# Two-layer transformer trunk with latent attention, gated linear attention and squared-ReLU MLPs

A Trainium2 kernel in Tile, and a series of changes to it. Each change is traced through the code, then its result is given.

The kernel keeps the activations feature-major in `xT` and runs a latent-attention layer, a gated-linear-attention layer and an MLP after each, with the last MLP ending in the final norm. Most large products run on `PE` from operands split into a high and a low part, so `mm3` and its relatives issue three matmuls per product. Each MLP walks the hidden dimension in eight blocks of 512; `step` multiplies one block down by quadrants with seven products, adds them to `S11`, `S12`, `S21`, `SU` and `S5`, and forms the next block's hidden values. Weights stream through the `wraw` and `comb` tiles by DMA, some summed in flight by accumulating `POOL` transfers. Tracked reads and writes, tile slots and a few explicit order calls decide what runs before what.

## The inputs

The reference program's inputs, by name, type and shape:

~~~text
x: float32 [1, 512, 1024]
positions: int32 [1, 512]
norm_mix: float32 [2, 1024]
norm_mlp: float32 [2, 1024]
mla_w_in: float32 [1, 1024, 704]
mla_q_norm: float32 [1, 384]
mla_w_uq: float32 [1, 384, 1536]
mla_kv_norm: float32 [1, 256]
mla_w_ukv: float32 [1, 256, 2048]
mla_w_o: float32 [1, 1024, 1024]
gla_w_in: float32 [1, 1024, 3088]
gla_w_gk_up: float32 [1, 16, 512]
gla_b_gk: float32 [1, 512]
gla_g_norm: float32 [1, 256]
gla_w_o: float32 [1, 1024, 1024]
mlp_w_up: float32 [2, 1024, 4096]
mlp_w_down: float32 [2, 4096, 1024]
final_norm: float32 [1024]
~~~

## The kernel

This version passes the check below. Parts that the changes do not touch are left out, as marked.

~~~python
from contextlib import ExitStack, nullcontext
from fractions import Fraction
import numpy as np
import concourse.bass as bass
import concourse.tile as tile
from concourse import mybir
from concourse._compat import with_exitstack
from concourse.masks import make_identity
F32 = mybir.dt.float32
F32R = mybir.dt.float32r
BF16 = mybir.dt.bfloat16
I32 = mybir.dt.int32
AF = mybir.ActivationFunctionType
ALU = mybir.AluOpType
AX = mybir.AxisListType
P = 128
D = 1024
S = 512
NT = S // P
ND = D // P
FF = 4096
FB = 512
TH = S // 2
MH = 8
NOPE = 128
ROPE = 64
VD = 128
QL = 384
KL = 256
GH = 4
DK = 512
HV = 256
RANK = 16
EPS = 1e-6
PACE = 1.27
Q_PART = 0.75
SCALE = (Q_PART / (NOPE + ROPE)) ** 0.5
GSCALE = 1.0 / 16.0
NEG = -1.0e30
MAGIC = 12582912.0
GAINS = ["norm_mix", "norm_mlp", "mla_q_norm", "mla_kv_norm", "gla_b_gk", "final_norm", "gla_g_norm"]
GAIN_COL = {"mix": 0, "mlp": 16, "qn": 32, "kvn": 35, "bgk": 37, "fin": 41, "gn": 49}
N_GAIN = 51
@with_exitstack
def trunk_kernel(ctx: ExitStack, tc: tile.TileContext, t_in: dict, out: bass.AP):
    nc = tc.nc
    PE, ACT, DVE, POOL, SP = nc.tensor, nc.scalar, nc.vector, nc.gpsimd, nc.sync
    const = ctx.enter_context(tc.tile_pool(name="const", bufs=1))
    sb = ctx.enter_context(tc.tile_pool(name="sb", bufs=1))
    count = [0]
    def uname(s):
        count[0] += 1
        return f"{s}_{count[0]}"
    BANKS = {False: {"a": 2, "b": 3, "c": 3}, True: {"b": 3, "c": 1}, "quad": {"u": 4}}
    psum = {}
    def psum_layout(paired):
        if psum:
            psum["es"].close()
        es = psum["es"] = ExitStack()
        psum["pool"] = es.enter_context(
            tc.tile_pool(name=uname("psum"), bufs=1, space=bass.MemoryType.PSUM, reuse_waits="tile")
        )
        psum["banks"] = BANKS[paired]
    def bank(tag):
        return psum["pool"].tile([P, 512], F32, tag=f"ps_{tag}", bufs=psum["banks"][tag], name=uname("ps"))
    def two_banks(tag):
        return psum["pool"].tile([P, 1024], F32, tag=f"ps_{tag}", bufs=1, name=uname("ps2"))
    def split_banks(tag):
        t = two_banks(tag)
        return [t[:, :512], t[:, 512:]]
    ctx.callback(lambda: psum["es"].close())
    psum_layout(False)
    def tmp(shape=(P, 512), dt=F32):
        return sb.tile(list(shape), dt, tag="tmp", bufs=6, name=uname("tmp"))
    SLOT_AT, SLOT_AT_FAR, KEEP_AT = 56, 32, 32
    slots = {}
    def slot_layout(at, bufs=16):
# ... lines 78 to 81 left out
        slots["pool"] = es.enter_context(tc.tile_pool(name=uname("slots"), bufs=1, reuse_waits="tile"))
        if at:
            slots["pool"].tile([P, at], F32, tag="gap", name=uname("gap"))
    ctx.callback(lambda: slots["es"].close())
    slot_layout(SLOT_AT)
    def slot(tag):
        return slots["pool"].tile([P, S], F32R, tag=f"set_{tag}", bufs=slots["bufs"], name=uname("set"))
    X_AT = 44
    both_room = []
    def both_parts(i, at=0):
        if not both_room:
            both_room.append(sb.tile([P, 16 * S + 64], F32R, tag="set_A", bufs=1, name="set"))
        o = at + i * 2 * S
        return both_room[0][:, o : o + 2 * S].rearrange("p (a t) -> p a t", a=2)
    def f(ap):
        return ap.bitcast(F32)
    def split(src, hi, lo, hi_eng=ACT, lo_eng=DVE, order=lambda i: i):
        if hi_eng is ACT:
            order(ACT.activation(hi, src, AF.Copy))
        else:
            hi_eng.tensor_copy(hi, src)
        lo_eng.tensor_tensor(lo, src, f(hi), ALU.subtract)
    def mm3(psum, w, x, start, stop):
        wh, wl = w
        xh, xl = x
        PE.matmul(psum, wh, xh, start=start, stop=False)
        PE.matmul(psum, wh, xl, start=False, stop=False)
        PE.matmul(psum, wl, xh, start=False, stop=stop)
    table = [None]
    def exp_set():
        table[0] = tc.keep_in_program_order(ACT.preload_act_table_set("natural_log_exp_and_others"))
    def act_e(*a, **k):
        with tc.issue_after(table[0].ins):
            return ACT.activation(*a, **k)
    ident = const.tile([P, P], F32, name="ident")
    make_identity(nc, ident)
    def tr(psum, src):
        PE.transpose(psum, src, ident[: src.shape[0], : src.shape[0]])
    def load(src, a, n):
        raw = sb.tile([P, a, n], F32, tag="wraw", bufs=2, name=uname("wraw"))
        SP.dma_start(raw, src)
        return raw
    W_ROOM, W_AT = 1152, 128
    AT_UP = (124, 60)
    def room_for(tag, a, n, at=W_AT):
        t = sb.tile([P, W_ROOM], F32R, tag=tag, bufs=4, name=uname(tag))
        return t[:, at : at + a * n].rearrange("p (a n) -> p a n", a=a)
    def piece(raw, a, n, order=lambda i: i, at=(W_AT, W_AT)):
        hi = room_for("wh", a, n, at[0])
        lo = room_for("wl", a, n, at[1])
        split(raw, hi, lo, order=order)
        return hi, lo
    def cut(pair, *idx):
        return tuple(t[idx] for t in pair)
    rope_es = ExitStack()
    rk = rope_es.enter_context(tc.tile_pool(name="rope_keep", bufs=1, reuse_waits="tile"))
    gains = const.tile([P, N_GAIN + NT + 32], F32, name="gains")
    pos_i = gains[:, N_GAIN : N_GAIN + NT].bitcast(I32)
    invf = gains[:, N_GAIN + NT :]
    xall = const.tile([P, ND, S], F32, name="xT")
    xT = [xall[:, j] for j in range(ND)]
    x_in = t_in["x"].rearrange("(j p) t -> p j t", p=P)
    def load_x(q, j):
        q.dma_start(xall[:, j], x_in[:, j])
    eps_t = const.tile([P, 1], F32, name="eps_t")
    DVE.memset(eps_t, EPS)
    one_t = const.tile([P, 1], F32, name="one_t")
    DVE.memset(one_t, 1.0)
    ones_r = const.tile([P, P], F32R, name="ones128")
    ones128 = f(ones_r)
    DVE.memset(ones128, 1.0)
    ident_b = rk.tile([P, P], BF16, name="ident_b")
    DVE.tensor_copy(ident_b, ident)
    causal = rk.tile([P, P], BF16, name="causal")
    DVE.memset(causal, 0.0)
    POOL.affine_select(causal, causal, [[-1, P]], ALU.is_ge, NEG, base=0, channel_multiplier=1)
    def inv_tile(n, pool):
        t = pool.tile([P, P], F32R, name=f"inv{n}")
        DVE.memset(f(t), 1.0 / n)
        return t
    inv_dr = inv_tile(D, const)
    inv_d = f(inv_dr)
    RB = 32
    row_eps = rk.tile([3 * RB, 1], F32, name="row_eps")
    row_mix = rk.tile([3 * RB, 1], F32, name="row_mix")
# ... lines 167 to 169 left out
    def row_weights(name, r, v):
        t = rk.tile([P, 3 * RB], F32R, name=name)
# ... lines 172 to 176 left out
    def gcol(name, j):
        c = GAIN_COL[name] + j
        return gains[:, c : c + 1]
# ... lines 180 to 190 left out
    def parts_of(acc, room):
        parts = room(), room()
        split(acc, *parts)
        return parts
    class Norm:
# ... lines 196 to 203 left out
        def square(self, src):
            if self.seen == 0:
                self.acc = sb.tile([P, S], F32, tag="acc", bufs=2, name=uname("acc"))
                i = ACT.activation(self.acc, src, AF.Square)
            else:
                s = tmp()
                i = ACT.activation(s, src, AF.Square)
                DVE.tensor_tensor(self.acc, self.acc, s, ALU.add)
            self.seen += 1
            if self.seen == self.n:
                self.close()
            return i
        def scaled(self, j, src, order=lambda i: i):
            parts = self.parts[j] = both_parts(j, X_AT if self.g == "mlp" else 0)
            hi, lo = parts[:, 0], parts[:, 1]
            g = gcol(self.g, self.g0 + j)
            self.copies[j] = order(ACT.activation(hi, src, AF.Copy, scale=g))
            DVE.scalar_tensor_tensor(lo, src, g, f(hi), ALU.mult, ALU.subtract)
            self.out[j] = (hi, lo)
        def add(self, j, src):
            self.scaled(j, src)
            self.square(src)
        def close(self):
            self.sums = parts_of(self.acc, self.room)
        def finish(self, tag="c"):
            m = bank(tag)
            for i in range(2):
                PE.matmul(m, self.inv, self.sums[i], start=i == 0, stop=i == 1)
            r = sb.tile([P, S], F32, tag="rstd", bufs=2, name=uname("rstd"))
            rsqrt(r, m, S)
            self.rstd = r
            return r
    def sm(n):
        return sb.tile([P, n], F32, tag="sm", bufs=10, name=uname("sm"))
    def small_rstd(ms, n, scale):
# ... lines 239 to 248 left out
        r = sb.tile([P, n], F32, tag="srstd", bufs=4, name=uname("srstd"))
# ... lines 250 to 253 left out
    def rope_turns():
        sh = (P, NT, 32)
        es = ExitStack()
        rp = es.enter_context(tc.tile_pool(name="rope", bufs=1, reuse_waits="tile"))
        def tmp(shape, dt=F32):
            return rp.tile(list(shape), dt, tag="rope", bufs=8, name=uname("rope"))
# ... lines 260 to 293 left out
        r = rk.tile([P, 2, NT, 32], F32, name="rope_turns")
# ... lines 295 to 301 left out
    def rope_tables(r, rx):
        tabs = rk.tile([P, 2, NT, 32], F32, name="rope_tabs")
        tc.keep_in_program_order(ACT.activation(tabs, r, AF.Sin, scale=2.0 * float(np.pi)))
        exp_set()
        tabs_q = rk.tile([P, 2, NT, 32], F32, name="rope_tabs_q")
        DVE.tensor_scalar(tabs_q, tabs, SCALE, None, ALU.mult)
        DVE.tensor_tensor(tabs, tabs, rx.unsqueeze(1).unsqueeze(3).to_broadcast([P, 2, NT, 32]), ALU.mult)
        return tabs[:, 0], tabs[:, 1], tabs_q[:, 0], tabs_q[:, 1]
    def a_type(psum, w, x, start=True, stop=True, cols=slice(None)):
        nk = len(x)
        for k in range(nk):
            mm3(psum, cut(w, slice(None), k, cols), x[k], start and k == 0, stop and k == nk - 1)
    def a_pair(psums, w, nrm, tag="c"):
        for k in range(ND):
            if k == 5:
                nrm.finish(tag)
            for j in range(2):
                mm3(psums[j], cut(w[j], slice(None), k), nrm.out[k], k == 0, k == ND - 1)
    def col_chunk(w2d, c0, n):
        return load(w2d[:, c0 : c0 + n].rearrange("(k p) n -> p k n", p=P), w2d.shape[0] // P, n)
    def mla(layer, nrm, first, pools):
        w_in = t_in["mla_w_in"][layer]
        w_uq = t_in["mla_w_uq"][layer].rearrange("(k p) (h c) -> p k h c", p=P, h=MH)
        w_ukv = t_in["mla_w_ukv"][layer].rearrange("(k p) (h c) -> p k h c", p=P, h=MH)
        X = nrm.out
        (es, keep), (pre, pp) = pools
        keep.tile([P, KEEP_AT], F32, tag="gap", name="gap_keep")
        def latent(psum, g, hi, lo, acc):
            ACT.activation(hi, psum, AF.Copy, scale=g)
            sq = tmp() if acc else f(slot("B"))
            ACT.activation(sq, psum, AF.Square)
# ... lines 333 to 339 left out
        CKV, CVL, CQ = [], [], []
        def latent_q(psum):
            j = len(CQ)
            hi, lo = (keep.tile([P, S], F32R, tag=f"cq{j}{x}", name=f"cq{j}{x}") for x in "hl")
            CQ.append(latent(psum, gcol("qn", 3 * layer + j), hi, lo, q_sq))
        pkv = [bank("a"), bank("a")]
        for k in range(ND):
# ... lines 347 to 351 left out
        KH = ND // 2
        raw = sb.tile([P, ND, 256], F32, tag="wraw", bufs=2, name=uname("wraw"))
        wq = []
        for h in range(2):
            ks = slice(h * KH, (h + 1) * KH)
            SP.dma_start(raw[:, ks], w_in[:, :256].rearrange("(k p) n -> p k n", p=P)[:, ks])
            wq.append(piece(raw[:, ks], KH, 256))
        for j in range(2):
            p = bank("c")
            for k in range(ND):
                mm3(p, cut(wq[k // KH], slice(None), k % KH, slice(j * P, (j + 1) * P)), X[k], k == 0, k == ND - 1)
            if j == 0:
                for i in range(2):
                    CVL.append(latent(pkv[i], gcol("kvn", 2 * layer + i), slot("B"), slot("B"), kv_sq))
                with tc.issue_after(nrm.copies[-1].ins):
                    for i in range(ND):
                        nrm.square(xT[i])
                kv_sums = parts_of(kv_sq[0], lambda: slot("B"))
            latent_q(p)
        raw = col_chunk(w_in, 256, P)
        w = piece(raw, ND, P)
        p = bank("b")
        a_type(p, w, X)
        latent_q(p)
        q_sums = parts_of(q_sq[0], lambda: slot("B"))
        raw = col_chunk(w_in, QL + KL, ROPE)
        wr = room_for("wh", ND, 2 * ROPE).rearrange("p k (a b) -> p k a b", a=2)
        ACT.activation(wr[:, :, 1, :], raw, AF.Copy)
        DVE.tensor_tensor(wr[:, :, 0, :], raw, f(wr[:, :, 1, :]), ALU.subtract)
# ... lines 381 to 385 left out
        kr = pp.tile([P, S], F32, tag="kr", name="kr")
# ... lines 387 to 394 left out
        part = tmp((3 * RB, S))
        ACT.activation(part, mean_x, AF.Copy, scale=row_mix)
        means = tmp((3 * RB, S))
        DVE.tensor_tensor(means, mean_l, part, ALU.add)
        rows = sb.tile([3 * RB, S], F32, tag="rstd", bufs=2, name=uname("rstd"))
        rsqrt(rows, means, S, row_eps)
        raw = sb.tile([P, 2, MH, VD], F32, tag="wraw", bufs=2, name="wraw_v")
# ... lines 402 to 404 left out
        V = [[None, None] for _ in range(NT)]
        VP = []
        def evac_v(t, hf, p):
            r = cols[:, t, 0:1]
            if t == NT - 1:
                V[t][hf] = keep.tile([P, 512], F32, tag=f"v{hf}", name=f"v{hf}")
# ... lines 411 to 417 left out
        for t in range(NT):
            tk = slice(t * P, (t + 1) * P)
            for hf in range(2):
# ... lines 421 to 423 left out
                if (t, hf) == (1, 1):
# ... lines 425 to 427 left out
                    cols = rk.tile([P, NT, 3], F32, name="cols")
# ... lines 429 to 436 left out
            if t == 1:
                r_kv = sb.tile([P, S], F32, tag="rstd", bufs=2, name=uname("rstd"))
                for i in range(P // RB):
                    SP.dma_start(r_kv[i * RB : (i + 1) * RB], rows[:RB])
                for j in range(2):
                    y = tmp()
                    DVE.scalar_tensor_tensor(y, pkv[j], gcol("kvn", 2 * layer + j), r_kv, ALU.mult, ALU.mult)
                    hi, lo = (keep.tile([P, S], F32R, tag=f"ckv{j}{x}", name=f"ckv{j}{x}") for x in "hl")
# ... lines 445 to 455 left out
        raw = sb.tile([P, 3, MH, ROPE], F32, tag="wraw", bufs=2, name="wraw_qr")
# ... lines 457 to 472 left out
        def project(h, tag="a"):
            if h % 4 == 0:
                raw = sb.tile([P, 3, 4, NOPE], F32, tag="wraw", bufs=2, name=uname("wraw_qn"))
# ... lines 476 to 478 left out
                raw = sb.tile([P, 2, 4, NOPE], F32, tag="wraw", bufs=2, name=uname("wraw_kn"))
# ... lines 480 to 488 left out
            for name, w, c, X_ in (("q", wn["p"], (h % 2) * P, CQ), ("k", wk["p"], (h % 4) * P, CKV)):
# ... lines 490 to 492 left out
                full = keep.tile([P, P], F32, tag=name + "f", bufs=2, name=uname(name + "f"))
                hi, lo = (keep.tile([P, S - c0], F32R, tag=name + x, bufs=2, name=uname(name + x)) for x in "hl")
# ... lines 495 to 507 left out
        def afterwards():
            return tc.issue_after(started[0]) if started else nullcontext()
        H = ROPE // 2
        cos, sin, cos_q, sin_q = tables
        def rotate(dst, src, c, s, shape, eng=DVE):
            ma, mb = tmp(shape), tmp(shape)
            DVE.tensor_tensor(ma, src, c, ALU.mult)
# ... lines 515 to 529 left out
        KA = keep.tile([P, S], F32R, tag="KA", name="KA")
        KB = keep.tile([P, S], F32R, tag="KB", name="KB")
# ... lines 532 to 536 left out
        HH = MH // 2
        QR = [f(slot("B")).rearrange("p (g h a c) -> p g h a c", g=2, h=HH, a=2) for _ in range(NT)]
        QST = {}
# ... lines 540 to 562 left out
        ap = aes.enter_context(tc.tile_pool(name="mla_attn", bufs=1, reuse_waits="tile"))
        def scores(h, q, k):
# ... lines 565 to 580 left out
            stats = [sb.tile([P, 4], F32, tag="stat", bufs=8, name=uname("stat")) for _ in range(NT)]
            def mask(o, m):
                DVE.tensor_tensor(o, o, m, ALU.add)
# ... lines 584 to 594 left out
            for i in (0, 2, 1, 3):
                st = stats[i]
                e = ap.tile([P, (i + 1) * P], F32, tag=f"pr{i}", bufs=1, name=uname("pr"))
# ... lines 598 to 604 left out
        O = [None] * MH
        def turn(probs):
            PT = []
            for js in ((0,), (1,), (2, 3)):
# ... lines 609 to 617 left out
                hi = ap.tile([P, n], F32R, tag=f"PTh{js[0]}", bufs=1, name=uname("PTh"))
                lo = ap.tile([P, n], F32R, tag=f"PTl{js[0]}", bufs=1, name=uname("PTl"))
# ... lines 620 to 622 left out
                if last:
                    full = ap.tile([P, P], F32, tag="PTf", bufs=1, name=uname("PTf"))
# ... lines 625 to 641 left out
        for h in range(MH):
# ... lines 643 to 653 left out
            PT = turn(probs)
# ... lines 655 to 660 left out
    def out_start(w2d, X, n, tags="aa"):
# ... lines 662 to 674 left out
        return ps_, raws, mms
    def out_proj(w2d, X, nxt, begun=None):
        ps_, raws, rest = begun or out_start(w2d, X, 0)
        rest()
        def add(m, p):
            DVE.tensor_tensor(xT[m], p, xT[m], ALU.add)
            nxt.add(m, xT[m])
# ... lines 682 to 691 left out
    def mlp(layer, nrm, nxt=None):
        w_up, w_dn = t_in["mlp_w_up"][layer], t_in["mlp_w_down"][layer]
        X = nrm.out
        NB = FF // FB
        KH = ND // 2
        first, second = slice(0, TH), slice(TH, S)
        es = ExitStack()
        fast = es.enter_context(tc.tile_pool(name=f"fast{layer}", bufs=1, reuse_waits="tile"))
        Q = [[[f(slot("B")) for _ in range(2)] for _ in range(2)] for _ in range(2)]
        if nxt:
            parts_tile = slots["pool"].tile([P, 8 * S + 8], F32R, tag="parts", name="hidden_parts")
# ... lines 703 to 707 left out
        s5 = fast.tile([P, 2 * S], F32, tag="sum", name="sum5")
        def laid(t):
            return t.rearrange("p (j t) -> p j t", t=TH) if nxt else t
# ... lines 711 to 715 left out
        def part_of(total, i):
            return total[:, 2 * i : 2 * i + 2] if nxt else total[:, i * 512 : (i + 1) * 512]
        def comb(i):
            return fast.tile([P, 2 * S], F32, tag=f"comb{i}", bufs=1, name=uname("comb"))
        def by_k(t, n):
            return t.rearrange("p (k n) -> p k n", k=n)
        def by_tile(v):
            return v.rearrange("p (j t) -> p j t", j=2)
        def signed(src, hi, lo, sign):
            ACT.activation(hi, src, AF.Copy, scale=sign)
            DVE.scalar_tensor_tensor(lo, src, sign, f(hi), ALU.mult, ALU.subtract)
        def parts_of_quad(src, sign=1.0):
            hi, lo = parts_room[turn[0] % 4]
            turn[0] += 1
            if sign == 1.0:
                split(src, hi, lo)
            else:
                signed(src, hi, lo, sign)
            return hi, lo
        def finish(src, half, th, q):
            r = tmp()
            r_t = nrm.rstd[:, (first, second)[th]].unsqueeze(1).to_broadcast([P, 2, TH])
            DVE.scalar_tensor_tensor(by_tile(r), by_tile(src), 0.0, r_t, ALU.min if half else ALU.max, ALU.mult)
            ACT.activation(q[half][th], r, AF.Square)
        def up_first(q):
            for c in range(2):
                raw = col_chunk(w_up, c * 256, 256)
                w = [piece(raw[:, :, j * P : (j + 1) * P], ND, P, at=AT_UP) for j in range(2)]
                ps_ = [bank("u"), bank("u")]
                if c == 0:
                    a_pair(ps_, w, nrm, "u")
                else:
                    for j in range(2):
                        a_type(ps_[j], w[j], X)
                for j in range(2):
                    r = tmp()
                    DVE.scalar_tensor_tensor(r, ps_[j], 0.0, nrm.rstd, ALU.max, ALU.mult)
                    for th in range(2):
                        ACT.activation(q[c][th][:, j * TH : (j + 1) * TH], r[:, th * TH : (th + 1) * TH], AF.Square)
        quad = {}
        def quadrants():
            lead, trail = range(KH), range(KH, ND)
            quad["11"] = [nrm.parts[k][:, :, first] for k in lead]
            quad["21"] = [nrm.parts[k][:, :, first] for k in trail]
            quad["22"] = [nrm.parts[k][:, :, second] for k in trail]
            t1, t2, t3, t4 = (by_k(comb(i), KH) for i in range(2, 6))
            for k in lead:
                g1, g2 = (gcol(nrm.g, nrm.g0 + j) for j in (k, k + KH))
                u, v = xT[k], xT[k + KH]
                ACT.activation(t3[:, k], u[:, second], AF.Copy, scale=g1)
                DVE.scalar_tensor_tensor(t3[:, k], v[:, second], g2, t3[:, k], ALU.mult, ALU.subtract)
                DVE.scalar_tensor_tensor(t2[:, k], u[:, first], g1, t3[:, k], ALU.mult, ALU.add)
                DVE.scalar_tensor_tensor(t4[:, k], v[:, first], g2, t2[:, k], ALU.mult, ALU.subtract)
                DVE.scalar_tensor_tensor(t1[:, k], v[:, second], g2, t2[:, k], ALU.mult, ALU.subtract)
            fast.tile([P, 120 if nxt else 104], F32, tag="gap", name=uname("gap"))
            size = KH * 2 * TH
            room = fast.tile([P, 4 * size + 4], F32R, tag="T", name=uname("T"))
            for i, (name, t, sign) in enumerate((("T2", t2, -1.0), ("T3", t3, 1.0), ("T1", t1, -1.0), ("T4", t4, -1.0))):
                parts = room[:, 4 + i * size : 4 + (i + 1) * size].rearrange("p (k a t) -> p k a t", k=KH, a=2)
                signed(t, parts[:, :, 0], parts[:, :, 1], sign)
                quad[name] = [parts[:, k] for k in lead]
        def residual():
            if nxt:
                ACT.activation(SU, SU, AF.Copy, scale=-1.0)
                DVE.scalar_tensor_tensor(S21, S21, -1.0, SU, ALU.mult, ALU.subtract)
                return
            def turned(tag, c, th):
                p = two_banks(tag)
                for t in range(2):
                    for j in range(4):
                        o = t * 512 + j * P
                        src = xT[4 * c + j][:, th * TH + t * P : th * TH + (t + 1) * P]
                        PE.matmul(p[:, o : o + P], src, ident, start=j == 0, stop=j == 3, is_transpose=True, skip_group_check=True)
                return p
            p, q = turned("d", 0, 0), turned("e", 0, 1)
            ACT.activation(S11, p, AF.Copy)
            ACT.activation(S12, q, AF.Copy)
            p, q = turned("d", 1, 1), turned("e", 1, 0)
            ACT.activation(SU, p, AF.Copy, scale=-1.0)
            DVE.scalar_tensor_tensor(S21, q, -1.0, SU, ALU.mult, ALU.subtract)
        W = {}
        def up_quadrant(b, c, h):
            cs = slice((b + 1) * FB + c * 256, (b + 1) * FB + c * 256 + 256)
            return w_up[h * KH * P : (h + 1) * KH * P, cs].rearrange("(k p) n -> p k n", p=P)
        def down_quadrant(b, c, h):
            ks = slice(b * FB + h * 256, b * FB + h * 256 + 256)
            return w_dn[ks, c * 512 : (c + 1) * 512].rearrange("(k p) n -> p k n", p=P)
        home = {"S1": 0, "dS1": 1, "d11": 4, "d12": 3, "dS3": 2, "d22": 5}
        def fetch(b, name):
            if name in ("A1", "A2"):
                c = int(name[1]) - 1
                if c == 0:
                    W[name] = col_chunk(w_up, (b + 1) * FB, 256)
                    return None
                W[name] = t = sb.tile([P, ND, 256], F32, tag="wraw", bufs=2, name=uname("wraw"))
                SP.dma_start(t[:, :KH], up_quadrant(b, 1, 0))
                POOL.dma_start(t[:, :KH], up_quadrant(b, 0, 0), accum_op=ALU.add)
                SP.dma_start(t[:, KH:], up_quadrant(b, 1, 1))
                return None
            q = up_quadrant if name == "S1" else down_quadrant
            W[name] = t = by_k(comb(home[name]), KH if name == "S1" else 2)
            plain, more = {
                "d11": ((0, 0), None), "d12": ((0, 1), None), "d22": ((1, 1), None),
                "S1": ((1, 1), (1, 0)), "dS1": ((1, 1), (1, 0)), "dS3": ((1, 0), (0, 0)),
            }[name]
            first_part = SP.dma_start(t, q(b, *plain))
            if more:
                POOL.dma_start(t, q(b, *more), accum_op=ALU.add)
            return first_part
        def up_product(t, a, q, start):
            w = piece(a, KH, 256, at=AT_UP)
            for j in range(2):
                o = t[:, j * TH : (j + 1) * TH]
                for k in range(KH):
                    wh, wl = cut(w, slice(None), k, slice(j * P, (j + 1) * P))
                    xh, xl = quad[q][k][:, 0], quad[q][k][:, 1]
                    for n, (a_, x_) in enumerate(((wh, xh), (wh, xl), (wl, xh))):
                        PE.matmul(o, a_, x_, start=start and j == 0 and k == 0 and n == 0, stop=k == KH - 1 and n == 2, skip_group_check=True)
        def down_product(t, a, parts, start):
            wh, wl = piece(a, 2, 512, at=AT_UP if nxt else (W_AT, W_AT))
            if nxt:
                xh, xl = parts
                for i in range(2):
                    for n, (w_, x_) in enumerate(((wh, xh), (wl, xh), (wh, xl))):
                        for j in (2 * i, 2 * i + 1):
                            o = t[i][:, j % 2 * TH : (j % 2 + 1) * TH] if isinstance(t, list) else t[:, j * TH : (j + 1) * TH]
                            for k in range(2):
                                ts = slice(k * TH, (k + 1) * TH)
                                opens = start and j % 2 == 0 and k == 0 and n == 0
                                PE.matmul(o, w_[:, k, j * P : (j + 1) * P], x_[:, ts], start=opens, stop=k == 1 and n == 2, skip_group_check=True)
                return
            for tt in range(2):
                o = t[tt] if isinstance(t, list) else t[:, tt * 512 : (tt + 1) * 512]
                for k in range(2):
                    xh, xl = cut(parts, slice(None), slice(k * TH + tt * P, k * TH + (tt + 1) * P))
                    for n, (x_, w_) in enumerate(((xh, wh[:, k]), (xh, wl[:, k]), (xl, wh[:, k]))):
                        PE.matmul(o, x_, w_, start=start and k == 0 and n == 0, stop=k == 1 and n == 2, skip_group_check=True)
        def step(b, q, r, after):
            (q11, q12), (q21, q22) = q
            A1, A2, s1 = W["A1"], W["A2"], W["S1"]
            a11, a12, s3, a22 = A1[:, :KH], A1[:, KH:], A2[:, :KH], A2[:, KH:]
            d11, d12, ds1, ds3, d22 = (W[n] for n in ("d11", "d12", "dS1", "dS3", "d22"))
            def copied(dst, src):
                ACT.activation(dst, src, AF.Copy)
                return dst
            def onto(total, a, parts, fresh=False):
                pair = [bank("u"), bank("u")]
                cols = [part_of(total, i) for i in range(2)]
                if not fresh:
                    for p, c in zip(pair, cols):
                        copied(laid(p), c)
                down_product(pair, a, parts, fresh)
                for p, c in zip(pair, cols):
                    copied(c, laid(p))
            w, w2, z, y = (bank("u") for _ in range(4))
            up_product(z, a11, "11", True)
            copied(y, z)
            DVE.tensor_tensor(a11, s1, a11, ALU.add)
            up_product(w, s1, "T1", True)
            copied(w2, w)
            after("S1")
            up_product(z, a11, "T2", False)
            u = copied(tmp(), z)
            up_product(y, a12, "21", False)
            finish(y, 0, 0, r)
            DVE.tensor_tensor(a12, a11, a12, ALU.add)
            up_product(z, s3, "T3", False)
            v = copied(tmp(), z)
            c = tmp()
            DVE.tensor_tensor(c, w2, v, ALU.add)
            finish(c, 1, 1, r)
            up_product(w, a12, "22", False)
            c = tmp()
            DVE.tensor_tensor(c, w, u, ALU.add)
            finish(c, 0, 1, r)
            after("A1")
            up_product(z, a22, "T4", False)
            finish(z, 1, 0, r)
            after("A2")
            d = two_banks("d")
            down_product(d, d11, parts_of_quad(q11), True)
            e = copied(two_banks("e"), d)
            DVE.tensor_tensor(d11, ds1, d11, ALU.add)
            DVE.tensor_tensor(q12, q22, q12, ALU.subtract)
            DVE.tensor_tensor(q11, q11, q12, ALU.add)
            p21 = parts_of_quad(q21)
            DVE.tensor_tensor(q21, q21, q11, ALU.subtract)
            onto(S21, d22, parts_of_quad(q21, -1.0))
            after("d22")
            down_product(e, d12, p21, False)
            DVE.tensor_tensor(S11, laid(e), S11, ALU.add)
            down_product(d, d11, parts_of_quad(q11, -1.0), False)
            e = copied(two_banks("e"), d)
            DVE.tensor_tensor(d12, d11, d12, ALU.add)
            after("d11")
            p22 = parts_of_quad(q22)
            DVE.tensor_tensor(q22, q22, q11, ALU.subtract)
            onto(S5, ds1, parts_of_quad(q22, -1.0), b == 0)
            after("dS1")
            down_product(e, d12, p22, False)
            DVE.tensor_tensor(S12, laid(e), S12, ALU.add)
            after("d12")
            down_product(d, ds3, parts_of_quad(q12), False)
            DVE.tensor_tensor(SU, laid(d), SU, ALU.add)
            after("dS3")
        up_first(Q[0])
        quadrants()
        residual()
        for name in ("A1", "S1", "A2", "d11", "dS1", "d22", "d12", "dS3"):
            fetch(0, name)
        last_raw, last, gain = [], [[], []], []
        def rounded(c):
            for i in range(2):
                raw = last_raw[2 * c + i]
                for k in range(2):
                    parts = both_parts(4 * c + 2 * i + k)
                    split(raw[:, k], parts[:, 0], parts[:, 1])
                    last[c].append((parts[:, 0], parts[:, 1]))
        def down_cols(c):
            return w_dn[(NB - 1) * FB :, c * 512 : (c + 1) * 512].rearrange("(k p) n -> p k n", p=P)
        def before_next(name):
            if name in ("A1", "A2"):
                last_raw.append(load(down_cols(len(last_raw)), 4, 512))
            if name == "dS1":
                DVE.tensor_tensor(S12, S12, S5, ALU.add)
        def at_the_end(name):
            if name in ("d11", "S1", "d12", "dS3"):
                i = len(last_raw)
                t = by_k(comb(home[name]), 2)
# ... lines 945 to 955 left out
            def after(name, b=b, final=final):
                if final:
                    return before_next(name) if nxt else at_the_end(name)
                fetch(b + 1, name)
            step(b, Q[b % 2], Q[(b + 1) % 2], after)
        q = Q[(NB - 1) % 2]
        if nxt:
            spare = fast.tile([P, 8 * KH * TH + 4], F32R, tag="T", name=uname("T"))[:, 4 : 4 + 2 * S]
# ... lines 964 to 969 left out
            for c in range(2):
# ... lines 971 to 975 left out
                for j, p in enumerate(ps_):
                    if j % 2 == 0:
                        w = piece(last_raw[c][:, :, j * P : (j + 2) * P], 4, 256, at=AT_UP)
                    for k in range(4):
                        wh, wl = cut(w, slice(None), k, slice(j % 2 * P, (j % 2 + 1) * P))
                        for n, (a, x) in enumerate(((wh, room[k][0]), (wh, room[k][1]), (wl, room[k][0]))):
                            PE.matmul(p, a, x, start=k == 0 and n == 0, stop=k == 3 and n == 2)
                    m = 4 * c + j
                    DVE.tensor_tensor(xT[m], p, xT[m], ALU.add)
                    nxt.add(m, xT[m])
            es.close()
            return
        hid = {}
        rows = {}
        def seed(o, total, th, c, sign=1.0):
            for i in range(2):
                cs = slice(i * 512, (i + 1) * 512)
                rows[2 * th + i, c] = total[:, cs], o[i]
                ACT.activation(o[i], total[:, cs], AF.Copy, scale=sign)
        seed([bank("u"), bank("u")], S11, 0, 0)
        for h, th in ((0, 0), (0, 1), (1, 0), (1, 1)):
            hid[h, th] = parts_of_quad(q[h][th])
        seed(split_banks("e"), S12, 1, 0)
        DVE.tensor_tensor(S21, S21, SU, ALU.add)
        DVE.tensor_tensor(SU, SU, S5, ALU.add)
        rounded(1)
        gain = gain[0]
        DVE.tensor_scalar(gain, gain, -0.5, None, ALU.mult)
        stats = [sm(3) for _ in range(NT)]
        seed([bank("u"), bank("u")], S21, 0, 1, -1.0)
        seed(split_banks("d"), SU, 1, 1, -1.0)
        def row(t, c):
            y, o = rows[t, c]
            for k in range(4):
                x = cut(hid[k // 2, t // 2], slice(None), slice(k % 2 * TH + t % 2 * P, k % 2 * TH + (t % 2 + 1) * P))
                w = last[c][k]
                for n, (a, b_) in enumerate(((x[0], w[0]), (x[0], w[1]), (x[1], w[0]))):
                    PE.matmul(o, a, b_, start=False, stop=k == 3 and n == 2, skip_group_check=True)
            stat = stats[t]
            sq = tmp()
            ACT.activation(sq, o, AF.Square, accum_out=stat[:, c : c + 1])
            part = stat[:, 2:3]
            if c == 0:
                DVE.tensor_tensor(y, o, gain[:, c * 512 : (c + 1) * 512], ALU.mult)
                DVE.tensor_scalar(part, stat[:, 0:1], 1.0 / D, EPS, ALU.mult, ALU.add)
                return
            l, y0, e, z, r = sm(1), sm(1), sm(1), sm(1), sm(1)
            act_e(l, stat[:, 1:2], AF.Ln, bias=part, scale=1.0 / D)
            act_e(y0, l, AF.Exp, scale=-0.5)
            DVE.scalar_tensor_tensor(e, stat[:, 1:2], 1.0 / D, part, ALU.mult, ALU.add)
            DVE.scalar_tensor_tensor(z, e, y0, y0, ALU.mult, ALU.mult)
            DVE.scalar_tensor_tensor(r, z, -3.0, y0, ALU.add, ALU.mult)
            out_t = out[t * P : (t + 1) * P]
            y_0 = rows[t, 0][0]
            DVE.scalar_tensor_tensor(y, o, r, gain[:, 512:], ALU.mult, ALU.mult)
            SP.dma_start(out_t[:, 512:], y)
            ACT.activation(y_0, y_0, AF.Copy, scale=r)
            ACT.dma_start(out_t[:, :512], y_0)
# ... lines 1034 to 1037 left out
    def gla(layer, nrm, vtag, ytag):
# ... lines 1039 to 1041 left out
        X = nrm.out
        es = ExitStack()
        gp = es.enter_context(tc.tile_pool(name="gla", bufs=1, reuse_waits="tile"))
        def b_type(c0, hf, done):
            banks = [bank("b"), bank("b"), bank("b"), bank("ac"[hf])]
            def mms(w, kk, k, t):
                xk = cut(X[k], slice(None), slice(t * P, (t + 1) * P))
                mm3(banks[t], xk, cut(w, slice(None), kk), k == 0, k == ND - 1)
# ... lines 1050 to 1068 left out
        G = {}
        def g_done(hf):
            G[hf] = gp.tile([P, NT, 2, HV], F32, tag="g", bufs=1, name=f"g{hf}")
# ... lines 1072 to 1083 left out
        def proj_qk(c):
# ... lines 1085 to 1089 left out
            for j in range(2):
# ... lines 1091 to 1093 left out
                if c < 2:
                    t = gp.tile([P, NT, 192], F32, tag="q", bufs=3, name=f"q{2 * c + j}")
                    p3, r3 = (v.rearrange("p (t c) -> p t c", t=NT) for v in (p, nrm.rstd))
                    DVE.scalar_tensor_tensor(t[:, :, :P], p3, float(P) ** -0.5, r3, ALU.mult, ALU.mult)
                else:
                    t = gp.tile([P, 2 * S], F32, tag="qk", bufs=2, name=f"qk{2 * c + j}")
# ... lines 1100 to 1108 left out
        rtok = sb.tile([P, NT], F32, tag="rtok", name="rtok")
# ... lines 1110 to 1134 left out
        V = [[None, None] for _ in range(NT)]
# ... lines 1136 to 1145 left out
        B = {}
        def gates(h):
# ... lines 1148 to 1156 left out
            T = gp.tile([P, 2 * S], F32, tag="T", bufs=3, name=uname("T"))
# ... lines 1158 to 1160 left out
            D_ = {}
# ... lines 1162 to 1170 left out
        A_of = [gp.tile([P, S], F32, tag=f"A{i}", name=f"A{i}") for i in range(2)]
        for A in A_of:
            POOL.memset(A, 0.0)
        AT = {}
        def levels(h):
# ... lines 1176 to 1221 left out
            def halves(m):
                e = gp.tile([P, 2, 256], F32, tag="E", bufs=1, name=uname("E"))
                ACT.activation(e.rearrange("p a (n c) -> p a n c", c=m), crossing(m), AF.Copy)
                def products():
# ... lines 1226 to 1236 left out
                    if m == 64:
                        AD = tuple(gp.tile([P, NT, P], F32R, tag=x, bufs=2, name=uname(x)) for x in ("ADh", "ADl"))
# ... lines 1239 to 1242 left out
            def turned():
                at["D"] = gp.tile([P, NT], F32, tag="D", bufs=2, name=uname("D"))
                DVE.tensor_copy(at["D"], T[P])
                e = gp.tile([P, 2 * S], F32R, tag="T", bufs=3, name=uname("qd"))
                at["q"] = e[:, : S - P], e[:, S : 2 * S - P]
                split(qd[:, P:], *at["q"])
                def products():
                    p = bank("c")[:, : S - P]
                    for i in range(NT - 1):
                        tr(p[:, i * P : (i + 1) * P], k[:, i * P : (i + 1) * P])
                    at["k"] = tuple(gp.tile([P, S - P], F32R, tag=x, bufs=2, name=uname(x)) for x in ("kth", "ktl"))
                    split(p, *at["k"])
                return products
# ... lines 1256 to 1268 left out
        Y = [None] * ND
        def head_values(h):
            vs = slice((h % 2) * HV, (h % 2 + 1) * HV)
            return [cut(V[j][h // 2], slice(None), vs) for j in range(NT)]
        def tile_of(pair, i):
            return cut(pair, slice(None), slice(i * P, (i + 1) * P))
        def states(h):
# ... lines 1276 to 1281 left out
            for i, o in enumerate(sums):
# ... lines 1283 to 1289 left out
                parts = gp.tile([P, 2, HV], F32R, tag="S", bufs=3, name=uname("S"))
# ... lines 1291 to 1305 left out
        def gated(h):
            at, hf = AT[h], h // 2
            at["ms"] = sb.tile([P, NT], F32, tag="gms", bufs=2, name=uname("gms"))
# ... lines 1309 to 1346 left out
        def heads():
            for h in (0, 2):
# ... lines 1349 to 1382 left out
                if h:
                    begun[0][2](4)
                yield from run((gather, h + 1))
        begun = []
        gates(0)
        for _ in rest:
# ... lines 1389 to 1399 left out
        es.close()
        return Y, begun[0]
    raw0 = sb.tile([P, ND, 256], F32, tag="wraw", bufs=2, name="wraw_ckv")
    src0 = t_in["mla_w_in"][0][:, QL : QL + KL].rearrange("(k p) n -> p k n", p=P)
    def load_part(k0, k1):
        SP.dma_start(raw0[:, k0:k1], src0[:, k0:k1])
    load_x(ACT, 0)
    load_part(0, 1)
    load_x(ACT, 1)
    SP.dma_start(gains, t_in["gains"])
    load_part(1, 2)
    load_part(2, 4)
    load_x(SP, 2)
    load_x(SP, 3)
    for k in (4, 6):
        load_part(k, k + 2)
        load_x(SP, k)
        load_x(SP, k + 1)
    exp_set()
    warm = bank("a")
    for _ in range(9):
        PE.matmul(warm[:, :P], ones128, ones128, start=True, stop=True)
    w0 = []
    for k0, k1 in ((0, 1), (1, 2), (2, 4), (4, 6), (6, 8)):
        w = piece(raw0[:, k0:k1], k1 - k0, KL, tc.keep_in_program_order)
        w0 += [(w, i) for i in range(k1 - k0)]
        for j in range(k0, k1):
            nrm.scaled(j, xT[j], tc.keep_in_program_order)
    mla_pools = []
    for name in ("mla_keep", "mla_pre"):
        pool_es = ExitStack()
        mla_pools.append((pool_es, pool_es.enter_context(tc.tile_pool(name=name, bufs=1, reuse_waits="tile"))))
    turns = rope_turns()
    O, begun = mla(0, nrm, w0, mla_pools)
    rope_es.close()
    n_mlp0 = Norm(ND, inv_dr, "mlp", 0)
    out_proj(t_in["mla_w_o"][0], O, n_mlp0, begun)
    ident_i = const.tile([P, P], I32, name="ident_i")
    DVE.tensor_copy(ident_i, ident)
    def block_mask(name, m, blocks, group):
# ... lines 1440 to 1444 left out
        mk = const.tile([P, n, blocks * m], I32, name=name)
# ... lines 1446 to 1454 left out
    slot_layout(SLOT_AT)
    Y, begun = gla(0, n_mix1, "B", "B")
    n_mlp1 = Norm(ND, inv_dr, "mlp", ND)
    out_proj(t_in["gla_w_o"][0], Y, n_mlp1, begun)
    psum_layout("quad")
    mlp(1, n_mlp1)
_INS = [
    "mla_w_in", "mla_w_uq", "mla_w_ukv", "mla_w_o", "gla_w_in", "gla_w_gk_up", "gla_w_o",
    "mlp_w_up", "mlp_w_down",
]
_INV_FREQ = [
# ... lines 1466 to 1474 left out
def build(nc, shapes):
    args = {}
    for name, (shape, dt) in shapes.items():
        args[name] = nc.dram_tensor(f"in_{name}_dram", shape, dt, kind="ExternalInput").ap()
    o = nc.dram_tensor("out_0_dram", (S, D), F32, kind="ExternalOutput").ap()
    with tile.TileContext(nc) as tc:
        trunk_kernel(tc, args, o)
def layout(inputs):
    arrs = {n: np.ascontiguousarray(inputs[n]) for n in _INS}
    arrs["x"] = np.ascontiguousarray(np.asarray(inputs["x"])[0].T)
    gains = np.concatenate([np.asarray(inputs[n]).reshape(-1, P) for n in GAINS]).T
    positions = np.ascontiguousarray(np.asarray(inputs["positions"]).reshape(NT, P).T)
    inv_freq = np.array([[float.fromhex(v) for v in _INV_FREQ]] * P, dtype=np.float32)
    arrs["gains"] = np.ascontiguousarray(np.concatenate([gains, positions.view(np.float32), inv_freq], axis=1))
    arrs["fin_row"] = np.ascontiguousarray(np.asarray(inputs["final_norm"]).reshape(1, D))
    return arrs
def kernel(**inputs):
    import concourse.bacc as _bacc
    from concourse.bass_utils import run_bass_kernel_spmd as _run
    nc = _bacc.Bacc("TRN2", target_bir_lowering=False, num_devices=1, dynamic_dma_scratch_size=4096)
    arrs = layout(inputs)
    build(nc, {n: (a.shape, mybir.dt.from_np(a.dtype)) for n, a in arrs.items()})
    r = _run(nc, [{f"in_{n}_dram": a for n, a in arrs.items()}], core_ids=[0])
    return np.ascontiguousarray(r.results[0]["out_0_dram"])[None]
~~~

## The check

Each version is built for the chip and then run in the instruction-level simulator with its race detector on. The run must end, and the outputs must be finite and agree with the reference within bounds. A version can fail by a data race (a PSUM bank conflict among them), a semaphore race, a deadlock, NaN or inf, wrong values, a read of memory that it has not written, or a refusal by the build. The simulator fills memory that was never written with NaN and refuses most reads of bytes that still belong to an earlier tile. Tile gives a tile its slot at its first write; tiles of one tag take their slots in the order in which the code first writes them, while other ready work may be reordered; a deadlock over slots is found when the kernel is built.

## Change 1, to the kernel above

~~~diff
--- before.py
+++ after.py
@@ -867,6 +867,19 @@
                 down_product(pair, a, parts, fresh)
                 for p, c in zip(pair, cols):
                     copied(c, laid(p))
+            def combined():
+                DVE.tensor_tensor(q12, q22, q12, ALU.subtract)
+                DVE.tensor_tensor(q11, q11, q12, ALU.add)
+            def negated():
+                DVE.tensor_tensor(q21, q21, q11, ALU.subtract)
+                return parts_of_quad(q21, -1.0)
+            p11, p21, m21 = None, None, None
+            if b == 0:
+                p11 = parts_of_quad(q11)
+                p21 = parts_of_quad(q21)
+                if not nxt:
+                    combined()
+                    m21 = negated()
             w, w2, z, y = (bank("u") for _ in range(4))
             up_product(z, a11, "11", True)
             copied(y, z)
@@ -887,28 +900,37 @@
             up_product(w, a12, "22", False)
             c = tmp()
             DVE.tensor_tensor(c, w, u, ALU.add)
+            if nxt and not b:
+                ACT.activation(SU, SU, AF.Copy, scale=-1.0)
+                tc.keep_in_program_order(DVE.scalar_tensor_tensor(S21, S21, -1.0, SU, ALU.mult, ALU.subtract))
             finish(c, 0, 1, r)
             after("A1")
             up_product(z, a22, "T4", False)
             finish(z, 1, 0, r)
             after("A2")
             d = two_banks("d")
-            down_product(d, d11, parts_of_quad(q11), True)
-            e = copied(two_banks("e"), d)
+            down_product(d, d11, p11 or parts_of_quad(q11), True)
+            e = two_banks("e")
+            begun = ACT.activation(e, d, AF.Copy)
+            def later():
+                return nullcontext() if b or nxt else tc.issue_after(begun.ins)
             DVE.tensor_tensor(d11, ds1, d11, ALU.add)
-            DVE.tensor_tensor(q12, q22, q12, ALU.subtract)
-            DVE.tensor_tensor(q11, q11, q12, ALU.add)
-            p21 = parts_of_quad(q21)
-            DVE.tensor_tensor(q21, q21, q11, ALU.subtract)
-            onto(S21, d22, parts_of_quad(q21, -1.0))
+            if not m21:
+                combined()
+                p21 = p21 or parts_of_quad(q21)
+                m21 = negated()
+            onto(S21, d22, m21)
             after("d22")
             down_product(e, d12, p21, False)
             DVE.tensor_tensor(S11, laid(e), S11, ALU.add)
-            down_product(d, d11, parts_of_quad(q11, -1.0), False)
+            with later():
+                m11 = parts_of_quad(q11, -1.0)
+            down_product(d, d11, m11, False)
             e = copied(two_banks("e"), d)
             DVE.tensor_tensor(d12, d11, d12, ALU.add)
             after("d11")
-            p22 = parts_of_quad(q22)
+            with later():
+                p22 = parts_of_quad(q22)
             DVE.tensor_tensor(q22, q22, q11, ALU.subtract)
             onto(S5, ds1, parts_of_quad(q22, -1.0), b == 0)
             after("dS1")
@@ -920,7 +942,8 @@
             after("dS3")
         up_first(Q[0])
         quadrants()
-        residual()
+        if not nxt:
+            residual()
         for name in ("A1", "S1", "A2", "d11", "dS1", "d22", "d12", "dS3"):
             fetch(0, name)
         last_raw, last, gain = [], [[], []], []
@@ -995,7 +1018,7 @@
         seed([bank("u"), bank("u")], S11, 0, 0)
         for h, th in ((0, 0), (0, 1), (1, 0), (1, 1)):
             hid[h, th] = parts_of_quad(q[h][th])
-        seed(split_banks("e"), S12, 1, 0)
+        seed([split_banks("e")[0], split_banks("d")[0]], S12, 1, 0)
         DVE.tensor_tensor(S21, S21, SU, ALU.add)
         DVE.tensor_tensor(SU, SU, S5, ALU.add)
         rounded(1)
@@ -1003,7 +1026,7 @@
         DVE.tensor_scalar(gain, gain, -0.5, None, ALU.mult)
         stats = [sm(3) for _ in range(NT)]
         seed([bank("u"), bank("u")], S21, 0, 1, -1.0)
-        seed(split_banks("d"), SU, 1, 1, -1.0)
+        seed([bank("u"), bank("u")], SU, 1, 1, -1.0)
         def row(t, c):
             y, o = rows[t, c]
             for k in range(4):
~~~

The change prepares some hidden parts before the first block's products, moves the sign turn of `SU` and `S21` into `step`, orders later parts after `begun`, and reassigns the seed banks. Two things are to be checked: whether `p11` and `p21` hold values from before `combined()` and `negated()` and outlive the `parts_room` rotation, and whether six seeds of `bank("u")` can share four slots.

With `b == 0`, `p11 = parts_of_quad(q11)` and `p21 = parts_of_quad(q21)` stand before `combined()`, which writes `q12` and `q11`, and before `negated()`, which writes `q21`. Both hold unchanged hidden values. A step still calls `parts_of_quad` seven times in one order: `p11`, `p21`, `m21`, `m11`, `p22`, negated `q22`, `q12`. Modulo four, `p22` takes the room of `p11` and negated `q22` that of `p21`. The products reading `p11` and `p21` stand earlier, and their tracked reads hold the overwrites back.

With `nxt` set, `residual` is skipped, so `step` turns `SU` and `S21` once, ahead of `onto(S21, d22, m21)` and of the addition into `SU`. The kept `DVE` turn needs nothing that stands later. `begun` only copies `d` to `e` and needs none of the parts placed behind it.

The two `S12` seeds take the slots of "e" and "d" after their last readers in the final `step`. The six `bank("u")` tiles are seeded from `S11`, `S21` and `SU`, two each. The first four fill the slots. The two for `SU` wait for the `S11` banks, which `row(0, 0)` and `row(1, 0)` release. Those rows touch no `SU` bank, so they can run past the waiting seeds, and no circle forms.

Verdict: it passes the check.

Result: the version passed the check.

## Change 2, on top of change 1

~~~diff
--- before.py
+++ after.py
@@ -99,7 +99,7 @@
         if hi_eng is ACT:
             order(ACT.activation(hi, src, AF.Copy))
         else:
-            hi_eng.tensor_copy(hi, src)
+            order(hi_eng.tensor_copy(hi, src))
         lo_eng.tensor_tensor(lo, src, f(hi), ALU.subtract)
     def mm3(psum, w, x, start, stop):
         wh, wl = w
@@ -126,10 +126,10 @@
     def room_for(tag, a, n, at=W_AT):
         t = sb.tile([P, W_ROOM], F32R, tag=tag, bufs=4, name=uname(tag))
         return t[:, at : at + a * n].rearrange("p (a n) -> p a n", a=a)
-    def piece(raw, a, n, order=lambda i: i, at=(W_AT, W_AT)):
+    def piece(raw, a, n, order=lambda i: i, at=(W_AT, W_AT), eng=ACT):
         hi = room_for("wh", a, n, at[0])
         lo = room_for("wl", a, n, at[1])
-        split(raw, hi, lo, order=order)
+        split(raw, hi, lo, eng, order=order)
         return hi, lo
     def cut(pair, *idx):
         return tuple(t[idx] for t in pair)
@@ -140,9 +140,9 @@
     invf = gains[:, N_GAIN + NT :]
     xall = const.tile([P, ND, S], F32, name="xT")
     xT = [xall[:, j] for j in range(ND)]
-    x_in = t_in["x"].rearrange("(j p) t -> p j t", p=P)
-    def load_x(q, j):
-        q.dma_start(xall[:, j], x_in[:, j])
+    x_in = t_in["x"].rearrange("p (j t) -> p j t", j=ND)
+    def load_x(q, j, n=1):
+        q.dma_start(xall[:, j : j + n], x_in[:, j : j + n])
     eps_t = const.tile([P, 1], F32, name="eps_t")
     DVE.memset(eps_t, EPS)
     one_t = const.tile([P, 1], F32, name="one_t")
@@ -320,7 +320,8 @@
     def col_chunk(w2d, c0, n):
         return load(w2d[:, c0 : c0 + n].rearrange("(k p) n -> p k n", p=P), w2d.shape[0] // P, n)
     def mla(layer, nrm, first, pools):
-        w_in = t_in["mla_w_in"][layer]
+        def in_part(name):
+            return t_in["mla_w_" + name].rearrange("p (k n) -> p k n", k=ND)
         w_uq = t_in["mla_w_uq"][layer].rearrange("(k p) (h c) -> p k h c", p=P, h=MH)
         w_ukv = t_in["mla_w_ukv"][layer].rearrange("(k p) (h c) -> p k h c", p=P, h=MH)
         X = nrm.out
@@ -354,7 +355,7 @@
         wq = []
         for h in range(2):
             ks = slice(h * KH, (h + 1) * KH)
-            SP.dma_start(raw[:, ks], w_in[:, :256].rearrange("(k p) n -> p k n", p=P)[:, ks])
+            SP.dma_start(raw[:, ks], in_part("q")[:, ks])
             wq.append(piece(raw[:, ks], KH, 256))
         for j in range(2):
             p = bank("c")
@@ -368,13 +369,13 @@
                         nrm.square(xT[i])
                 kv_sums = parts_of(kv_sq[0], lambda: slot("B"))
             latent_q(p)
-        raw = col_chunk(w_in, 256, P)
+        raw = load(in_part("last_q"), ND, P)
         w = piece(raw, ND, P)
         p = bank("b")
         a_type(p, w, X)
         latent_q(p)
         q_sums = parts_of(q_sq[0], lambda: slot("B"))
-        raw = col_chunk(w_in, QL + KL, ROPE)
+        raw = load(in_part("rope"), ND, ROPE)
         wr = room_for("wh", ND, 2 * ROPE).rearrange("p k (a b) -> p k a b", a=2)
         ACT.activation(wr[:, :, 1, :], raw, AF.Copy)
         DVE.tensor_tensor(wr[:, :, 0, :], raw, f(wr[:, :, 1, :]), ALU.subtract)
@@ -775,10 +776,6 @@
                 signed(t, parts[:, :, 0], parts[:, :, 1], sign)
                 quad[name] = [parts[:, k] for k in lead]
         def residual():
-            if nxt:
-                ACT.activation(SU, SU, AF.Copy, scale=-1.0)
-                DVE.scalar_tensor_tensor(S21, S21, -1.0, SU, ALU.mult, ALU.subtract)
-                return
             def turned(tag, c, th):
                 p = two_banks(tag)
                 for t in range(2):
@@ -1423,7 +1420,7 @@
         es.close()
         return Y, begun[0]
     raw0 = sb.tile([P, ND, 256], F32, tag="wraw", bufs=2, name="wraw_ckv")
-    src0 = t_in["mla_w_in"][0][:, QL : QL + KL].rearrange("(k p) n -> p k n", p=P)
+    src0 = t_in["mla_w_kv"].rearrange("p (k n) -> p k n", k=ND)
     def load_part(k0, k1):
         SP.dma_start(raw0[:, k0:k1], src0[:, k0:k1])
     load_x(ACT, 0)
@@ -1482,7 +1479,7 @@
     psum_layout("quad")
     mlp(1, n_mlp1)
 _INS = [
-    "mla_w_in", "mla_w_uq", "mla_w_ukv", "mla_w_o", "gla_w_in", "gla_w_gk_up", "gla_w_o",
+    "mla_w_uq", "mla_w_ukv", "mla_w_o", "gla_w_in", "gla_w_gk_up", "gla_w_o",
     "mlp_w_up", "mlp_w_down",
 ]
 _INV_FREQ = [
@@ -1502,9 +1499,15 @@
     o = nc.dram_tensor("out_0_dram", (S, D), F32, kind="ExternalOutput").ap()
     with tile.TileContext(nc) as tc:
         trunk_kernel(tc, args, o)
+def by_partition(a):
+    return np.ascontiguousarray(a.reshape(ND, P, -1).transpose(1, 0, 2).reshape(P, -1))
 def layout(inputs):
     arrs = {n: np.ascontiguousarray(inputs[n]) for n in _INS}
-    arrs["x"] = np.ascontiguousarray(np.asarray(inputs["x"])[0].T)
+    arrs["x"] = by_partition(np.asarray(inputs["x"])[0].T)
+    w_in = np.asarray(inputs["mla_w_in"])[0]
+    cuts = {"q": (0, 256), "last_q": (256, QL), "kv": (QL, QL + KL), "rope": (QL + KL, QL + KL + ROPE)}
+    for name, (c0, c1) in cuts.items():
+        arrs["mla_w_" + name] = by_partition(w_in[:, c0:c1])
     gains = np.concatenate([np.asarray(inputs[n]).reshape(-1, P) for n in GAINS]).T
     positions = np.ascontiguousarray(np.asarray(inputs["positions"]).reshape(NT, P).T)
     inv_freq = np.array([[float.fromhex(v) for v in _INV_FREQ]] * P, dtype=np.float32)
~~~

The change stores `x` and the column cuts of `mla_w_in` partition-major on the host, loads them through matching views, adds an engine choice to `piece`, and drops a branch of `residual`. Two things are to be checked: whether `by_partition` and each "p (k n)" view agree on element order and column range, and whether no remaining code needs `w_in`, `mla_w_in` or the removed branch.

`by_partition` reshapes a `(1024, n)` array to `(8, 128, n)`, swaps the first two axes and flattens, so row `p` holds source rows `k * 128 + p` for `k` from 0 to 7. The views "p (k n) -> p k n" and "p (j t) -> p j t" with `ND` read element `[p, k, n]` from source row `k * 128 + p`, as "(k p) n -> p k n" did. The cuts are columns 0–256, 256–384, 384–640 and 640–704. These are the ranges of the old slices `[:, :256]`, `col_chunk(w_in, 256, P)`, `QL : QL + KL` and `col_chunk(w_in, QL + KL, ROPE)`.

`build` makes one argument per entry of `arrs`, so `mla_w_q`, `mla_w_last_q`, `mla_w_kv` and `mla_w_rope` exist under the names that `in_part` and `src0` ask for. The host takes `[0]` of `mla_w_in`, and the call is `mla(0, ...)`, so the layer matches. Each printed load from `w_in` is replaced. `residual()` stands under `if not nxt`, so its deleted branch was never entered. `piece` defaults to `eng=ACT`, which `split` receives as `hi_eng`.

Verdict: it passes the check.

Result: the version passed the check.

## Change 3, on top of change 2

~~~diff
--- before.py
+++ after.py
@@ -1015,7 +1015,7 @@
         seed([bank("u"), bank("u")], S11, 0, 0)
         for h, th in ((0, 0), (0, 1), (1, 0), (1, 1)):
             hid[h, th] = parts_of_quad(q[h][th])
-        seed([split_banks("e")[0], split_banks("d")[0]], S12, 1, 0)
+        seed(split_banks("e"), S12, 1, 0)
         DVE.tensor_tensor(S21, S21, SU, ALU.add)
         DVE.tensor_tensor(SU, SU, S5, ALU.add)
         rounded(1)
@@ -1023,7 +1023,7 @@
         DVE.tensor_scalar(gain, gain, -0.5, None, ALU.mult)
         stats = [sm(3) for _ in range(NT)]
         seed([bank("u"), bank("u")], S21, 0, 1, -1.0)
-        seed([bank("u"), bank("u")], SU, 1, 1, -1.0)
+        seed(split_banks("d"), SU, 1, 1, -1.0)
         def row(t, c):
             y, o = rows[t, c]
             for k in range(4):
@@ -1424,24 +1424,23 @@
     def load_part(k0, k1):
         SP.dma_start(raw0[:, k0:k1], src0[:, k0:k1])
     load_x(ACT, 0)
+    SP.dma_start(gains, t_in["gains"])
     load_part(0, 1)
     load_x(ACT, 1)
-    SP.dma_start(gains, t_in["gains"])
     load_part(1, 2)
+    load_x(ACT, 2)
     load_part(2, 4)
-    load_x(SP, 2)
     load_x(SP, 3)
-    for k in (4, 6):
-        load_part(k, k + 2)
-        load_x(SP, k)
-        load_x(SP, k + 1)
+    load_part(4, 8)
+    load_x(SP, 4, 2)
+    load_x(SP, 6, 2)
     exp_set()
     warm = bank("a")
     for _ in range(9):
         PE.matmul(warm[:, :P], ones128, ones128, start=True, stop=True)
     w0 = []
     for k0, k1 in ((0, 1), (1, 2), (2, 4), (4, 6), (6, 8)):
-        w = piece(raw0[:, k0:k1], k1 - k0, KL, tc.keep_in_program_order)
+        w = piece(raw0[:, k0:k1], k1 - k0, KL, tc.keep_in_program_order, eng=ACT if k0 else DVE)
         w0 += [(w, i) for i in range(k1 - k0)]
         for j in range(k0, k1):
             nrm.scaled(j, xT[j], tc.keep_in_program_order)
~~~

The change seeds `S12` and `SU` from whole `split_banks` tiles, regroups the opening DMAs, and makes the first weight piece's high part on `DVE`. Two things are to be checked: whether the single-slot tiles "e" and "d" are free when those seeds first write them, and whether the `tc.keep_in_program_order` sequence stays satisfiable with its first copy on `DVE`.

The last readers of the final step's tiles are `DVE.tensor_tensor(S12, laid(e), S12, ALU.add)` for "e" and `DVE.tensor_tensor(SU, laid(d), SU, ALU.add)` for "d". The new seeds read `S12` and `SU`, so each follows the reader that frees its single slot. The remaining seeds take four `bank("u")` tiles for four slots. In all, 4 + 2 + 2 banks hold eight seeds, and no seed waits for a `row`.

The row matmuls use `start=False`. The Trainium skill's page "PSUM — Partial Sum Buffer" states that engine writes leave the written bits alone and that such a matmul adds where they are set. `down_product` has covered all 512 columns of both banks of "d" and "e", so the seeds are added to.

The regrouped loads still fill each of the eight slices of `raw0` and of `xall` once. Only `k0 == 0` selects `DVE`. `order(hi_eng.tensor_copy(hi, src))` hands over that instruction, as `step` already does for a `DVE` operation. The copy reads `raw0[:, 0:1]` and takes the first of four fresh `wh` rooms. It stands ahead of every `scaled` activation and needs none of them.

Verdict: it passes the check.

Result: the version passed the check.

## Change 4, on top of change 1

This one passes the check and is taken as given; a later change starts from it.

~~~diff
--- before.py
+++ after.py
@@ -775,10 +775,6 @@
                 signed(t, parts[:, :, 0], parts[:, :, 1], sign)
                 quad[name] = [parts[:, k] for k in lead]
         def residual():
-            if nxt:
-                ACT.activation(SU, SU, AF.Copy, scale=-1.0)
-                DVE.scalar_tensor_tensor(S21, S21, -1.0, SU, ALU.mult, ALU.subtract)
-                return
             def turned(tag, c, th):
                 p = two_banks(tag)
                 for t in range(2):
~~~

## Change 5, to the kernel above

~~~diff
--- before.py
+++ after.py
@@ -887,6 +887,9 @@
             up_product(w, a12, "22", False)
             c = tmp()
             DVE.tensor_tensor(c, w, u, ALU.add)
+            if nxt and not b:
+                ACT.activation(SU, SU, AF.Copy, scale=-1.0)
+                tc.keep_in_program_order(DVE.scalar_tensor_tensor(S21, S21, -1.0, SU, ALU.mult, ALU.subtract))
             finish(c, 0, 1, r)
             after("A1")
             up_product(z, a22, "T4", False)
~~~

The change adds to `step`, for block 0 when `nxt` is set, a negation of `SU` and an update of `S21` from it. Two things are to be checked: whether `SU` and `S21` are sign-turned exactly once across `residual` and `step`, and whether the added operations are ordered before `onto(S21, ...)` and the accumulation into `SU`.

With `nxt` set, `residual()` still runs before the first `step`. Its branch sets `SU` to its negative, then sets `S21` to `-S21 - SU`. Call the entries before it u and v: afterwards `SU` holds -u and `S21` holds u - v. The block sums build on that form. The added lines run under `nxt and not b`, so in block 0 of the same MLP the same two operations run again. `SU` becomes u, and `S21` becomes -(u - v) - u, which is v - 2u. The signs are turned twice.

The order itself holds. The added operations stand ahead of `onto(S21, d22, ...)` and of `DVE.tensor_tensor(SU, laid(d), SU, ALU.add)`, and the reads and writes of both totals are tracked. The second turn is therefore what block 0 accumulates onto.

After this, `step` only adds products to the two totals, and the products are unchanged. `SU` carries an error of 2u and `S21` one of 2v - 3u through all blocks. Both errors are as large as the residual itself, so every later layer starts from wrong activations.

Verdict: it gives wrong values.

Result: the version gave wrong values.

~~~text
output 0 (1, 512, 1024): relative error 7.985e-01 (under 2e-2 is asked for); farthest at (0, 141, 836): 13.877474784851074 for -11.151588439941406
~~~

## Change 6, on top of change 4

~~~diff
--- before.py
+++ after.py
@@ -938,8 +938,7 @@
             after("dS3")
         up_first(Q[0])
         quadrants()
-        if not nxt:
-            residual()
+        residual()
         for name in ("A1", "S1", "A2", "d11", "dS1", "d22", "d12", "dS3"):
             fetch(0, name)
         last_raw, last, gain = [], [[], []], []
~~~

The change calls `residual()` unconditionally, so it also runs in the MLP that has `nxt` set. Two things are to be checked: whether the transposing body of `residual` writes what `S11`, `S12`, `SU` and `S21` must hold, in their layout, when `nxt` is set, and whether `SU` and `S21` enter the block 0 sums with the right sign after `step` updates them.

`turned` transposes 128 by 128 blocks of `xT`, so its result has tokens on partitions: entry (r, m) is token `128 * (m // 512) + r`, feature m modulo 512, of its quadrant. With `nxt` set, `down_product` computes `w_[:, k, j * P : (j + 1) * P]` transposed times `x_[:, ts]`. Its output has features on partitions: entry (r, m) is feature `128 * (m // 256) + r`, token m modulo 256. `residual()` now copies the first form into `S11`, `S12`, `SU` and `S21`, and `step` adds the second form through `laid`. Partition 5, column 0 of `S11` receives token 5, feature 0, to which feature 5, token 0 is added. The residual is overwritten in the wrong layout.

The signs are wrong as well. The body leaves `SU` as -p and `S21` as p - q; the block 0 lines under `nxt and not b` then make them p and q - 2p. This second fault comes later, because `residual()` runs before `step`.

All four quadrants of the first MLP's sums thus hold mixed entries, and the final output disagrees with the reference.

Verdict: it gives wrong values.

Result: the version gave wrong values.

~~~text
output 0 (1, 512, 1024): relative error 7.983e-01 (under 2e-2 is asked for); farthest at (0, 66, 271): -13.7158784866333 for 14.394759178161621
~~~
